# A change to a kernel

A Trainium2 kernel in Tile for eight cores. Each change is traced through the code before it is run; then its result is given, and at the end why.

## The inputs

From the reference program:

~~~python
D_MODEL = 1024
BATCH = 1
SEQ = 2048
DEPTH = 2
PLE_DIM = 256
RET_HEADS = 4
RET_HEAD_DIM = 128
SB_HEADS = 4
SB_HEAD_DIM = 128
RET_WIDTH = RET_HEADS * RET_HEAD_DIM
SB_WIDTH = SB_HEADS * SB_HEAD_DIM
EVEN_WIDTH = RET_WIDTH + SB_WIDTH
EVEN_PROJ = 4 * RET_WIDTH + 4 * SB_WIDTH
RET_CHUNK = 128
SB_BLOCK = 128
ROPE_BASE = 10000.0
RWKV_HEAD_DIM = 64
RWKV_HEADS = D_MODEL // RWKV_HEAD_DIM
DECAY_LORA = 64
ICLR_LORA = 64
VRES_LORA = 32
N_EVEN = (DEPTH + 1) // 2
N_ODD = DEPTH // 2
N_VRES = max(N_ODD - 1, 0)
RMS_EPS = 1e-6
GN_EPS = 1e-5
LNX_EPS = 64e-5
kernel_name = "hybrid_retention_stickbreak_rwkv7_ple"
_drawn_inputs = setup_float32
def setup_float32(seed: int = 0) -> dict:
    key = jax.random.key(0)
    ks = jax.random.split(key, 32)
    nrm = lambda kk, shape, s: jax.random.normal(kk, shape, jnp.float32) * s
    uni = lambda kk, shape: jax.random.uniform(kk, shape, jnp.float32)
    D = D_MODEL
    return {
        "x": nrm(ks[0], (BATCH, SEQ, D), 1.0),
        "p": nrm(ks[1], (DEPTH, BATCH, SEQ, PLE_DIM), 1.0),
        "norm_gain": 1.0 + nrm(ks[2], (DEPTH, D), 0.1),
        "final_gain": 1.0 + nrm(ks[3], (D,), 0.1),
        "ple_proj": nrm(ks[4], (DEPTH, PLE_DIM, D), PLE_DIM ** -0.5),
        "ple_gate": nrm(ks[5], (DEPTH, D, D), D ** -0.5),
        "even_w_in": nrm(ks[6], (N_EVEN, D, EVEN_PROJ), D ** -0.5),
        "even_w_out": nrm(ks[7], (N_EVEN, EVEN_WIDTH, D), EVEN_WIDTH ** -0.5),
        "ret_gn_gain": 1.0 + nrm(ks[8], (N_EVEN, RET_WIDTH), 0.1),
        "odd_mu": uni(ks[9], (N_ODD, 6, D)),
        "odd_w_in": nrm(ks[10], (N_ODD, 4, D, D), D ** -0.5),
        "odd_w_out": nrm(ks[11], (N_ODD, D, D), D ** -0.5),
        "rwkv_w0": -6.0 + 5.0 * uni(ks[12], (N_ODD, D)),
        "rwkv_w1": nrm(ks[13], (N_ODD, D, DECAY_LORA), D ** -0.5),
        "rwkv_w2": nrm(ks[14], (N_ODD, DECAY_LORA, D), 0.1 * DECAY_LORA ** -0.5),
        "rwkv_a0": nrm(ks[15], (N_ODD, D), 0.1),
        "rwkv_a1": nrm(ks[16], (N_ODD, D, ICLR_LORA), D ** -0.5),
        "rwkv_a2": nrm(ks[17], (N_ODD, ICLR_LORA, D), 0.1 * ICLR_LORA ** -0.5),
        "rwkv_v0": 1.0 + nrm(ks[18], (N_VRES, D), 0.1),
        "rwkv_v1": nrm(ks[19], (N_VRES, D, VRES_LORA), D ** -0.5),
        "rwkv_v2": nrm(ks[20], (N_VRES, VRES_LORA, D), 0.1 * VRES_LORA ** -0.5),
        "rwkv_k_k": 0.85 + nrm(ks[21], (N_ODD, D), 0.1),
        "rwkv_k_a": 1.0 + nrm(ks[22], (N_ODD, D), 0.1),
        "rwkv_r_k": nrm(ks[23], (N_ODD, RWKV_HEADS, RWKV_HEAD_DIM), 0.1),
        "rwkv_lnx_gain": 1.0 + nrm(ks[24], (N_ODD, D), 0.1),
        "rwkv_lnx_bias": nrm(ks[25], (N_ODD, D), 0.02),
    }
def setup_float32(seed=0):
    import zlib
    import numpy as np
    out = dict(_drawn_inputs(seed))
    spreads = {}
    factors = {'rwkv_w1': 8.0,
     'rwkv_w2': 8.0,
     'rwkv_a0': 3.966,
     'rwkv_a1': 3.974,
     'rwkv_a2': 4.009,
     'rwkv_lnx_bias': 8.0}
    for name, (base, spread) in spreads.items():
        noise = np.random.default_rng([zlib.crc32(name.encode()), seed]).standard_normal(out[name].shape)
        drawn = base * np.exp(spread * noise) if base else spread * noise
        out[name] = __import__('jax').numpy.asarray(drawn.astype(out[name].dtype))
    for name, factor in factors.items():
        out[name] = (out[name] * factor).astype(out[name].dtype)
    return out
def setup_inputs():
    return {k: jnp.asarray(v).astype(jnp.bfloat16) for k, v in setup_float32(0).items()}
~~~

## The kernel

This version passes the check below. Parts that the changes do not touch are left out, as marked.

~~~python
import numpy as np
import concourse.bass as bass
from concourse import mybir
from contextlib import ExitStack
BF = mybir.dt.bfloat16
F32 = mybir.dt.float32
AF = mybir.ActivationFunctionType
OP = mybir.AluOpType
PSUM = bass.MemoryType.PSUM
G8 = [list(range(8))]
def input_shard_spec():
    return {
        "ret_gn_gain": (None, ("core_a", "core_b")),
        "rwkv_lnx_gain": (None, ("core_a", "core_b", "hbm")),
    }
def _core_consts():
    out = np.zeros((8, 128, 900), np.float64)
    half = 64
    inv = (np.float32(10000.0) ** (-np.arange(half, dtype=np.float32) / np.float32(half))).astype(np.float32)
    ar = np.arange(128)
    for c in range(8):
        h, p = c // 2, c % 2
        lg = np.log(1.0 - 2.0 ** (-5.0 - h))
        for t in range(2):
            pos = (256 * c + 128 * t + ar).astype(np.float32)
            ang = (pos[:, None] * inv[None, :]).astype(np.float32).astype(np.float64)
            out[c, :, 64 * t:64 * t + 64] = np.cos(ang)
            out[c, :, 128 + 64 * t:128 + 64 * t + 64] = np.sin(ang)
            out[c, :, 256 + 64 * t:256 + 64 * t + 64] = -np.sin(ang)
        for t in range(2):
            j = 128 * t + ar[:, None]
            i = 128 * p + ar[None, :]
            m = np.where(i >= j, np.exp(np.maximum(i - j, 0) * lg), 0.0) * 128.0 ** -0.5
            out[c, :, 384 + 128 * t:512 + 128 * t] = m
            neg = np.where(j < i, 0.0, -30000.0)
            out[c, :, 640 + 128 * t:768 + 128 * t] = neg
            out[c, :, 896 + t] = np.exp((255 - 128 * t - ar) * lg) * 128.0 ** -0.5
        out[c, :, 898] = np.exp(256 * lg)
        out[c, :, 899] = 0.0 if c == 0 else 1.0
    qd = np.zeros((8, 128, 128))
    for c in range(8):
        h, p = c // 2, c % 2
        lg = np.log(1.0 - 2.0 ** (-5.0 - h))
        qd[c] = np.exp((128 * p + ar + 1) * lg)[None, :]
    return np.concatenate([out, qd], axis=2).astype(np.float32)
def _shared_consts():
    P = 128
    cols = []
    ident = np.eye(P)
    cols.append(ident)
    cols.append(np.ones((P, P)))
    cols.append(-np.ones((P, P)))
    kk = np.arange(P)
    cols.append(-(kk[:, None] >= kk[None, :]).astype(float))
    bo = np.zeros((P, P))
    bo[:64, :64] = 1
    bo[64:, 64:] = 1
    cols.append(bo)
    cols.append(bo / 64)
    cols.append(np.ones((P, P)) / 128)
    a = np.arange(64)
    s, t = a[:, None], a[None, :]
    strict = (s < t).astype(float)
    incl = (s <= t).astype(float)
    st = lambda m: np.concatenate([m, m], 0)
    cols.append(st(np.concatenate([strict, -incl], 1)))
    cols.append(st(np.concatenate([strict, incl], 1)))
    i64 = np.eye(64)
    cols.append(st(i64))
    tt, ss = a[:, None], a[None, :]
    def lvl(b):
        return ((tt // (2 * b) == ss // (2 * b)) & ((tt // b) % 2 == 1) & ((ss // b) % 2 == 0)).astype(float)
    cols.append(st(-lvl(1)))
    cols.append(st(i64 - lvl(1).T))
    for b in (2, 4, 8, 16, 32):
        cols.append(st(i64 - lvl(b)))
    return np.concatenate(cols, 1).astype(np.float32)
def kernel(tc, ins, outs):
    nc = tc.nc
    V, A, Pl, T = nc.vector, nc.scalar, nc.gpsimd, nc.tensor
    import ml_dtypes
    cc_dram = nc.inline_tensor(_core_consts(), name="core_consts")
    sc_dram = nc.inline_tensor(_shared_consts().astype(ml_dtypes.bfloat16), name="shared_consts")
    reset = np.ones((128, 2048), np.float32)
    reset[:, ::64] = 0.0
    rs_dram = nc.inline_tensor(reset.astype(ml_dtypes.bfloat16), name="reset_mask")
    out = outs[0]
    es = ExitStack()
    def flat(ap, s):
        return ap.rearrange(s)
    with es:
        cst = es.enter_context(tc.sbuf_pool(name="cst", bufs=1))
        wp = es.enter_context(tc.sbuf_pool(name="wp", bufs=1))
        act0 = es.enter_context(tc.sbuf_pool(name="act0", bufs=1))
        def open_pool(stack, name, bufs=1):
            return stack.enter_context(tc.tile_pool(name=name, bufs=bufs, reuse_waits="tile"))
        l0 = ExitStack()
        wm = open_pool(l0, "wm0")
        a0 = open_pool(l0, "a0")
        l0a = ExitStack()
        act = open_pool(l0a, "a0a")
        pid = nc.sync.partition_id()
        sc = cst.tile([128, 1664], BF, name="sc")
        nc.sync.dma_start(out=sc[:], in_=sc_dram[:, :])
        xn = act.tile([128, 3, 1024], BF, name="xn", tag="xn")
        x2 = ins["x"]
        nc.sync.dma_start(out=xn[:, 0:2, :], in_=x2[0, bass.ds(pid * 256, 256), :].rearrange("(t p) d -> p t d", p=128))
        prow = (pid * 256 + 2047) % 2048
        nc.sync.dma_start(out=xn[0:1, 2, :], in_=x2[0, bass.ds(prow, 1), :])
        vr = act.tile([16, 1024], BF, name="vr")
        V.memset(vr[:], 0.0)
        nc.scalar.dma_start(out=vr[0:2, :], in_=ins["norm_gain"][:, :])
        cc = cst.tile([128, 1028], F32, name="cc")
        nc.sync.dma_start(out=cc[:], in_=cc_dram[bass.ds(pid, 1), :, :].rearrange("a p f -> p (a f)"))
        nc.scalar.dma_start(out=vr[2:8, :], in_=ins["odd_mu"][0, :, :])
        for r, nm in ((8, "rwkv_w0"), (9, "rwkv_a0"), (10, "rwkv_k_k"), (11, "rwkv_k_a"), (13, "rwkv_lnx_bias")):
            nc.scalar.dma_start(out=vr[r:r + 1, :], in_=ins[nm][:, :])
        nc.scalar.dma_start(out=vr[12:13, :], in_=ins["rwkv_r_k"][:, :, :].rearrange("a h n -> a (h n)"))
        nc.scalar.dma_start(out=vr[14:15, 0:128], in_=ins["ret_gn_gain"][:, :])
        nc.scalar.dma_start(out=vr[15:16, 0:128], in_=ins["rwkv_lnx_gain"][:, :])
        def load_w(src, tag, n, bufs, eng, pool=None):
            t = (pool or wp).tile([128, 8, n], BF, name=tag, tag=tag, bufs=bufs)
            eng.dma_start(out=t[:], in_=src.rearrange("(k p) f -> p k f", p=128))
            return t
        win = ins["even_w_in"]
        W = {}
        order0 = (0, 1, 2, 5, 4, 6, 3, 7)
        for n, q in enumerate(order0):
            W[q] = load_w(win[0, :, 512 * q:512 * q + 512], "wb", 512, 6, nc.sync if n % 2 else nc.scalar)
        pn = act.tile([128, 2, 2, 256], BF, name="pn")
        for l in range(2):
            nc.sync.dma_start(out=pn[:, l, :, :], in_=ins["p"][l, 0, bass.ds(pid * 256, 256), :].rearrange("(t p) d -> p t d", p=128))
        pnh = act.tile([1, 256], BF, name="pnh")
        nc.sync.dma_start(out=pnh[:], in_=ins["p"][0, 0, bass.ds(prow, 1), :])
        wout0 = load_w(ins["even_w_out"][0], "wmo", 1024, 1, nc.scalar, wm)
        wgate0 = load_w(ins["ple_gate"][0], "wmg", 1024, 1, nc.sync, wm)
        wple = []
        def load_ple(l):
            t = wp.tile([128, 2, 1024], BF, name=f"wple{l}", tag="wple")
            nc.scalar.dma_start(out=t[:], in_=ins["ple_proj"][l].rearrange("(k p) f -> p k f", p=128))
            wple.append(t)
        load_ple(0)
        fgb = cst.tile([128, 1024], BF, name="fgb")
        nc.scalar.dma_start(out=fgb[:], in_=ins["final_gain"][:].partition_broadcast(128))
        ident = sc[:, 0:128]
        ones = sc[:, 128:256]
        nones = sc[:, 256:384]
# ... lines 148 to 153 left out
        I64 = sc[:, 1152:1216]
        nm1 = sc[:, 1216:1280]
        sg1T = sc[:, 1280:1344]
        sgl = [sc[:, 1344 + 64 * k:1408 + 64 * k] for k in range(5)]
        nhalf = cst.tile([128, 260], F32, name="nhalf")
        V.memset(nhalf[:], -0.5)
        epsr = cst.tile([128, 4], F32, name="epsr")
# ... lines 161 to 163 left out
        V.memset(epsr[:, 3:4], 0.0)
        mneg = cst.tile([128, 256], BF, name="mneg")
        V.tensor_copy(mneg[:], cc[:, 640:896])
        pl0 = ExitStack()
        p2 = pl0.enter_context(tc.tile_pool(name="p2", bufs=3, space=PSUM))
        p1 = pl0.enter_context(tc.tile_pool(name="p1", bufs=2, space=PSUM))
        def ps2(dt=F32):
            return p2.tile([128, 1024 if dt == F32 else 2048], dt, name="ps2", tag="ps2")
        def ps1(dt=F32):
            return p1.tile([128, 512 if dt == F32 else 1024], dt, name="ps1", tag="ps1")
        xT = a0.tile([128, 8, 258], BF, name="xT")
# ... lines 175 to 184 left out
        pv = ps1(BF)
        for k in range(8):
            T.transpose(pv[:, 16 * k:16 * k + 16], vr[:, 128 * k:128 * k + 128], sc[0:16, 0:16])
        vt = cst.tile([128, 8, 16], F32, name="vt")
        V.tensor_copy(vt[:], pv[:, 0:128].rearrange("p (k v) -> p k v", k=8))
        def rms_T(src, w, dst, gcol, sq):
            pss = ps1()
            for k in range(8):
                T.matmul(pss[:, 0:w], lhsT=ones, rhs=sq[:, k, 0:w], start=(k == 0), stop=(k == 7))
            ms = act0.tile([128, 260], F32, name="ms", tag="ms")
            V.tensor_scalar(ms[:, 0:w], pss[:, 0:w], 1.0 / 1024, 1e-6, op0=OP.mult, op1=OP.add)
            rstd = act0.tile([128, 260], F32, name="rstd", tag="rstd")
            Pl.tensor_tensor(rstd[:, 0:w], ms[:, 0:w], nhalf[:, 0:w], op=OP.pow)
            for k in range(8):
                V.scalar_tensor_tensor(dst[:, k, 0:w], src[:, k, 0:w], vt[:, k, gcol:gcol + 1], rstd[:, 0:w], op0=OP.mult, op1=OP.mult)
        sq0 = act.tile([128, 8, 258], BF, name="sq", tag="xn")
        A.activation(sq0[:, :, 0:257], xT[:, :, 0:257], AF.Square)
        hn = a0.tile([128, 8, 258], BF, name="hn", tag="hn")
        rms_T(xT, 257, hn, 0, sq0)
        sA = act.tile([128, 8, 896], BF, name="sA", tag="sA")
        rA = a0.tile([128, 8, 896], BF, name="rA", tag="rA")
        sB = act.tile([128, 8, 640], BF, name="sB", tag="sB")
        rB = a0.tile([128, 8, 640], BF, name="rB", tag="rB")
        def exchange(dst, src):
            with tc.collective(replica_groups=G8, shared_outs=[dst[:]], sems=1) as c:
                (r,) = c.sems
                n = c.remote_dma_broadcast_einops(dst[:], src[:], remote_sem=r, rearrange="R p S f -> S p R f")
                c.wait_inc(r, n, acquire=[dst[:]])
        def nat(q):
            ps = ps2()
            for t in range(2):
                for k in range(8):
                    T.matmul(ps[:, 512 * t:512 * t + 512], lhsT=hn[:, k, 128 * t:128 * t + 128], rhs=W[q][:, k, :], start=(k == 0), stop=(k == 7))
            return ps
        def rope(ps, name):
            o = act.tile([128, 2, 4, 128], BF, name=name, tag="qk")
            t1 = act.tile([128, 2, 4, 128], BF, name="t1", tag="t1")
            t2 = act.tile([128, 2, 4, 128], BF, name="t2", tag="t2")
# ... lines 223 to 231 left out
            return o
        def head_tr(src):
            ps = ps1(BF)
            for h in range(4):
                for t in range(2):
                    T.transpose(ps[:, 256 * h + 128 * t:256 * h + 128 * t + 128], src[:, t, h, :], ident)
            return ps
        def dup(buf, o, n):
            bv = buf[:].rearrange("p (h d) f -> p h d f", d=2)
            V.tensor_copy(bv[:, :, 1, o:o + n], bv[:, :, 0, o:o + n])
        def d0(buf, o, n):
            return buf[:].rearrange("p (h d) f -> p h d f", d=2)[:, :, 0, o:o + n]
        qr = rope(nat(0), "qr")
# ... lines 245 to 255 left out
        exchange(rA, sA)
        def projT(q, w, evac):
            ps = ps2()
            for h in range(4):
                for k in range(8):
                    T.matmul(ps[:, 256 * h:256 * h + 256], lhsT=W[q][:, k, 128 * h:128 * h + 128], rhs=hn[:, k, 0:256], start=(k == 0), stop=(k == 7))
            return ps
# ... lines 263 to 271 left out
        sg0 = a0.tile([128, 8, 258], BF, name="sg0", tag="sg0")
# ... lines 273 to 289 left out
        pT = act0.tile([128, 2, 2, 258], BF, name="pT")
# ... lines 291 to 296 left out
        l0b = ExitStack()
        act = open_pool(l0b, "a0b")
        sb = open_pool(l0b, "sb0", 2)
        s2 = a0.tile([128, 8, 2, 130], BF, name="s2")
        r2 = a0.tile([128, 8, 2, 130], BF, name="r2")
        V.memset(s2[:], 0.0)
        qd = act.tile([128, 8, 128], BF, name="qd")
        Pl.tensor_tensor(qd[:], rA[:, :, 0:128], cc[:, 900:1028].unsqueeze(1).broadcast_to([128, 8, 128]), op=OP.mult)
        kd = act.tile([128, 8, 2, 128], BF, name="kd")
        for t in range(2):
            V.tensor_scalar(kd[:, :, t, :], rA[:, :, 384 + 128 * t:512 + 128 * t], cc[:, 896 + t:897 + t], None, op0=OP.mult)
        sm = act.tile([128, 8, 2, 128], BF, name="sm")
# ... lines 309 to 320 left out
        Sf = act.tile([128, 7, 128], F32, name="Sf")
# ... lines 322 to 326 left out
        Sb = act.tile([128, 7, 128], BF, name="Sb")
# ... lines 328 to 335 left out
        o16 = act.tile([128, 1024], BF, name="o16")
# ... lines 337 to 340 left out
        od = act.tile([128, 1024], BF, name="od")
        V.tensor_tensor(od[:], o16[:], pm[:], op=OP.subtract)
        osq = act.tile([128, 1024], BF, name="osq")
# ... lines 344 to 347 left out
        orl = act.tile([128, 1024], F32, name="orl")
        A.activation(orl[:], pvv[:], AF.Ln, bias=epsr[:, 0:1])
        orr = orl
        A.activation(orr[:], orl[:], AF.Exp, scale=-0.5)
        V.scalar_tensor_tensor(s2[:, :, 0, 0:128], od[:].rearrange("p (i f) -> p i f", i=8), vt[:, 0, 14:15], orr[:].rearrange("p (i f) -> p i f", i=8), op0=OP.mult, op1=OP.mult)
        zero = cst.tile([128, 512], BF, name="zero")
        V.memset(zero[:], 0.0)
        oacc = [ps1(), ps1()]
        for hf in range(2):
            T.matmul(oacc[hf][:], lhsT=zero[:, 0:128], rhs=zero[:], start=True, stop=False, skip_group_check=True)
        R = act.tile([128, 2, 512], BF, name="R")
        V.memset(R[:], 0.0)
        for J in range(7, -1, -1):
            for hf in (1, 0):
# ... lines 362 to 375 left out
                e1 = sb.tile([128, 2, 512], F32, name="e1", tag="e1")
# ... lines 377 to 379 left out
                sp = sb.tile([128, 2, 512], BF, name="sp", tag="sp")
# ... lines 381 to 386 left out
                w = sb.tile([128, 2, 512], BF, name="w", tag="w")
# ... lines 388 to 393 left out
        for hf in range(2):
# ... lines 395 to 404 left out
        mx = act.tile([128, 8, 258], BF, name="mx", tag="mx")
# ... lines 406 to 411 left out
        h1 = act.tile([128, 8, 258], F32, name="h1", tag="h1")
        h1b = act.tile([128, 8, 258], BF, name="h1b", tag="h1b")
        def pairT(w, rhs, kk, wd, f):
            ps = ps2()
            psv = ps[:].rearrange("p (a f) -> p a f", a=2)
            for a in range(2):
                for k in range(kk):
                    T.matmul(psv[:, a, 0:wd], lhsT=w[:, k, 128 * (f + a):128 * (f + a) + 128], rhs=rhs(k), start=(k == 0), stop=(k == kk - 1))
            return psv
# ... lines 421 to 424 left out
        sgg = act.tile([128, 8, 258], BF, name="sgg", tag="sgg")
        h2 = act0.tile([128, 8, 258], F32, name="h2", tag="h2")
        sq1 = act.tile([128, 8, 258], BF, name="sq", tag="sq")
# ... lines 428 to 434 left out
        W1 = {}
        owin = ins["odd_w_in"]
        for n, (q, hf) in enumerate([(1, 0), (1, 1), (2, 0), (2, 1), (0, 0), (0, 1), (3, 0), (3, 1)]):
            W1[q, hf] = load_w(owin[0, q, :, 512 * hf:512 * hf + 512], "wb", 512, 6, nc.sync if n % 2 else nc.scalar)
        lw1 = wp.tile([128, 8, 128], BF, name="lw1")
        nc.sync.dma_start(out=lw1[:, :, 0:64], in_=ins["rwkv_w1"][0].rearrange("(k p) f -> p k f", p=128))
        nc.sync.dma_start(out=lw1[:, :, 64:128], in_=ins["rwkv_a1"][0].rearrange("(k p) f -> p k f", p=128))
        lw2 = wp.tile([64, 2, 1024], BF, name="lw2")
        nc.sync.dma_start(out=lw2[:, 0, :], in_=ins["rwkv_w2"][0])
        nc.sync.dma_start(out=lw2[:, 1, :], in_=ins["rwkv_a2"][0])
        load_ple(1)
        hn1 = act0.tile([128, 8, 258], BF, name="hn1", tag="hn1")
# ... lines 447 to 454 left out
        xx = act.tile([128, 8, 256], BF, name="xx")
        V.tensor_tensor(xx[:, :, 1:256], hn1[:, :, 0:255], hn1[:, :, 1:256], op=OP.subtract)
        V.tensor_tensor(xx[:, :, 0:1], hn1[:, :, 256:257], hn1[:, :, 0:1], op=OP.subtract)
        def lerp(pi):
            xs = act.tile([128, 8, 256], BF, name="xs", tag="xs", bufs=2)
            for k in range(8):
                V.scalar_tensor_tensor(xs[:, k, :], xx[:, k, :], vt[:, k, 2 + pi:3 + pi], hn1[:, k, 0:256], op0=OP.mult, op1=OP.add)
            return xs
        big = {}
        def buf(nm, dt=BF, tag=None, pool=None):
            t = (pool or act).tile([128, 8, 256], dt, name=nm, tag=tag or nm)
            big[nm] = t
            return t
# ... lines 468 to 471 left out
        tw = act.tile([64, 256], BF, name="tw")
# ... lines 473 to 477 left out
        ta = act.tile([64, 256], BF, name="ta")
# ... lines 479 to 493 left out
        rsm = act.tile([128, 2048], BF, name="rsm", tag="ksm")
        nc.sync.dma_start(out=rsm[:], in_=rs_dram[:, :])
# ... lines 496 to 499 left out
        sC = act.tile([128, 8, 1296], BF, name="sC")
        rC = a1s.tile([128, 8, 1296], BF, name="rC")
        scf = act.tile([128, 8, 8], F32, name="scf")
# ... lines 503 to 509 left out
        Pl.tensor_tensor(gx[:], gc[:], ld[:], op=OP.subtract)
        def proj1(pi, q):
            xs = lerp(pi)
            r = []
            for hf in range(2):
                ps = ps2()
                for a in range(4):
                    for k in range(8):
                        T.matmul(ps[:, 256 * a:256 * a + 256], lhsT=W1[q, hf][:, k, 128 * a:128 * a + 128], rhs=xs[:, k, :], start=(k == 0), stop=(k == 7))
                r.append(ps)
            return r
        hv = lambda t, hf: t[:, 4 * hf:4 * hf + 4, :]
        p4 = lambda ps: ps[:].rearrange("p (a f) -> p a f", a=4)
        omka = cst.tile([128, 8], F32, name="omka")
# ... lines 524 to 534 left out
        f1 = act.tile([128, 2, 8, 256], BF, name="f1", tag="F1")
        kkT, ksq = f1[:, 0], f1[:, 1]
        f2 = act.tile([128, 2, 8, 256], BF, name="f2", tag="F2")
        kT, rkn = f2[:, 0], f2[:, 1]
        for hf, ps in enumerate(proj1(1, 1)):
# ... lines 540 to 544 left out
        V.tensor_tensor(ksq, kkT, kkT, op=OP.mult)
        for hf in range(2):
# ... lines 547 to 549 left out
            ksm = act.tile([128, 1024], F32, name="ksm", tag="ksm", bufs=1)
# ... lines 551 to 553 left out
        V.tensor_tensor(kkT, kkT, rkn, op=OP.mult)
# ... lines 555 to 558 left out
        for hf, ps in enumerate(proj1(2, 2)):
            A.copy(hv(vT, hf), p4(ps))
        for hf in range(2):
# ... lines 562 to 567 left out
        for hf, ps in enumerate(proj1(0, 0)):
# ... lines 569 to 572 left out
        for hf, ps in enumerate(proj1(3, 3)):
# ... lines 574 to 578 left out
        for hf in range(2):
# ... lines 580 to 585 left out
        pl0.close()
        l1a.close()
        l1b = ExitStack()
        wm = open_pool(l1b, "wm1")
        wout1 = load_w(ins["odd_w_out"][0], "wmo", 1024, 1, nc.scalar, wm)
        wgate1 = load_w(ins["ple_gate"][1], "wmg", 1024, 1, nc.sync, wm)
        act = a1s
        pl1 = ExitStack()
        p2 = pl1.enter_context(tc.tile_pool(name="q2", bufs=2, space=PSUM))
        p1 = pl1.enter_context(tc.tile_pool(name="q1", bufs=4, space=PSUM))
        l1c = ExitStack()
        sc2 = open_pool(l1c, "sc2", 2)
        rcf = act.tile([128, 8, 8], F32, name="rcf")
        V.tensor_tensor(rcf[:], rC[:, :, 1280:1288], rC[:, :, 1288:1296], op=OP.add)
        dcy = act.tile([128, 33], F32, name="dcy")
        grf = act.tile([128, 33], F32, name="grf")
# ... lines 602 to 605 left out
        s4 = wm.tile([128, 8, 256], BF, name="s4")
        r4 = wm.tile([128, 8, 256], BF, name="r4")
        Sst = act.tile([128, 33, 64], BF, name="Sst")
        V.memset(Sst[:, 0, :], 0.0)
        def mk(nm, w, dt=BF, bufs=2):
            return sc2.tile([128, w], dt, name=nm, tag=nm, bufs=bufs)
        b8 = lambda m, w: m.unsqueeze(1).broadcast_to([128, 8, w])
        qs = [(h, j, c) for j in range(4) for h in range(2) for c in range(2)]
        for g in range(4):
            def rv(h, j, off, lo, n):
                return rC[64 * h:64 * h + 64, 2 * g + j // 2, off + 128 * (j % 2) + lo:off + 128 * (j % 2) + lo + n]
            def vn(c, j, h):
                o = 1024 + 128 * (j % 2) + 64 * h
                return rC[64 * c:64 * c + 64, 2 * g + j // 2, o:o + 64]
            def kr2(h, j, c):
                o = 128 * (j % 2) + 64 * c
                return rC[64 * h:64 * h + 64, 2 * g + j // 2, 0:512].rearrange("p (a t) -> p a t", a=2)[:, :, o:o + 64]
            hj = lambda h, j: 4 * h + j
# ... lines 624 to 631 left out
            AM = mk("AM", 1024)
            BM = mk("BM", 1024)
# ... lines 634 to 637 left out
            psC = ps2()
# ... lines 639 to 641 left out
            IAT = mk("IAT", 512)
            q8 = lambda t: t[:].rearrange("p (q t) -> p q t", q=8)
            Pl.tensor_tensor(q8(IAT), AMv[:, :, 0, :], b8(I64, 64), op=OP.add)
            TX = mk("TX", 1024)
# ... lines 646 to 648 left out
            Pl.tensor_tensor(TXv[:, 0], q8(t0), b8(I64, 64), op=OP.add)
            V.tensor_tensor(TXv[:, 1], q8(IAT), b8(sg1T, 64), op=OP.mult)
            ptr = ps2(BF)
# ... lines 652 to 656 left out
            RHS = mk("RHS", 1024)
# ... lines 658 to 663 left out
            for li in range(5):
                px = ps1()
# ... lines 666 to 670 left out
                pt2 = ps2()
# ... lines 672 to 677 left out
                TX = mk("TX", 1024)
# ... lines 679 to 682 left out
            pz = ps1()
# ... lines 684 to 688 left out
            pw2 = ps2()
# ... lines 690 to 693 left out
            WU = mk("WU", 1024)
            A.copy(WU[:], pw2[:])
            pp = ps2()
# ... lines 697 to 708 left out
            PT = mk("PT", 512)
            cj = lambda t: t[:].rearrange("p (c j f) -> p c j f", c=2, j=4)
# ... lines 711 to 717 left out
            QD = mk("QD", 512, F32)
            dv = dcy[:, 8 * g:8 * g + 8].rearrange("p (j c) -> p c j", c=2).unsqueeze(3).broadcast_to([128, 2, 4, 64])
            V.tensor_tensor(cj(QD), pqv[:, :, 0], dv, op=OP.mult)
            YI = mk("YI", 512)
            A.copy(cj(YI), pqv[:, :, 1])
            pcn = ps1()
# ... lines 724 to 731 left out
            py = ps1()
# ... lines 733 to 741 left out
            pmn = ps1()
# ... lines 743 to 747 left out
            pvr = ps1()
# ... lines 749 to 754 left out
        exchange(r4, s4)
# ... lines 756 to 767 left out
        fo = act.tile([128, 2, 1024], BF, name="fo")
        fall = act.tile([128, 8, 1024], BF, name="fall0")
        fall1 = act.tile([128, 8, 1024], BF, name="fall1")
        for t in range(2):
# ... lines 772 to 775 left out
            gt = act.tile([128, 1024], F32, name=f"gt{t}", tag="gt")
# ... lines 777 to 787 left out
            ss = act.tile([128, 2], F32, name=f"ss{t}")
            junk = act.tile([128, 1024], BF, name=f"junk{t}", tag="junk")
            A.activation(junk[:], h4[:], AF.Square, accum_out=ss[:, 0:1])
            V.tensor_scalar(ss[:, 0:1], ss[:, 0:1], 1.0 / 1024, 1e-6, op0=OP.mult, op1=OP.add)
            Pl.tensor_tensor(ss[:, 1:2], ss[:, 0:1], nhalf[:, 0:1], op=OP.pow)
# ... lines 793 to 805 left out
~~~

## The check

Each version is built for the chip and then run in the instruction-level simulator with its race detector on. The run must end, and the outputs must be finite and agree with the reference within bounds. A version can fail by a data race, a semaphore race, a deadlock, NaN or inf, wrong values, a read of memory that it has not written, or a refusal by the build. The simulator fills memory that was never written with NaN and refuses most reads of bytes that still belong to an earlier tile. Tile gives a tile its slot at its first write; tiles of one tag take their slots in the order in which the code first writes them, while other ready work may be reordered; a deadlock over slots is found when the kernel is built.

## Change 1, to the kernel above

~~~diff
--- before.py
+++ after.py
@@ -100,48 +100,53 @@
         l0a = ExitStack()
         act = open_pool(l0a, "a0a")
         pid = nc.sync.partition_id()
-        sc = cst.tile([128, 1664], BF, name="sc")
-        nc.sync.dma_start(out=sc[:], in_=sc_dram[:, :])
+        ms_pre = ExitStack()
+        ms_pre.enter_context(tc.manual_schedule(engines={mybir.EngineType.Activation, mybir.EngineType.SP}))
+        A.preload_act_table_set("natural_log_exp_and_others")
+        vr0 = act.tile([2, 1024], BF, name="vr0")
+        nc.scalar.dma_start(out=vr0[:], in_=ins["norm_gain"][:, :])
         xn = act.tile([128, 3, 1024], BF, name="xn", tag="xn")
         x2 = ins["x"]
         nc.sync.dma_start(out=xn[:, 0:2, :], in_=x2[0, bass.ds(pid * 256, 256), :].rearrange("(t p) d -> p t d", p=128))
         prow = (pid * 256 + 2047) % 2048
         nc.sync.dma_start(out=xn[0:1, 2, :], in_=x2[0, bass.ds(prow, 1), :])
+        sc = cst.tile([128, 1664], BF, name="sc")
+        nc.scalar.dma_start(out=sc[:], in_=sc_dram[:, :])
         vr = act.tile([16, 1024], BF, name="vr")
         V.memset(vr[:], 0.0)
-        nc.scalar.dma_start(out=vr[0:2, :], in_=ins["norm_gain"][:, :])
-        cc = cst.tile([128, 1028], F32, name="cc")
-        nc.sync.dma_start(out=cc[:], in_=cc_dram[bass.ds(pid, 1), :, :].rearrange("a p f -> p (a f)"))
-        nc.scalar.dma_start(out=vr[2:8, :], in_=ins["odd_mu"][0, :, :])
+        Pl.dma_start(out=vr[2:8, :], in_=ins["odd_mu"][0, :, :])
         for r, nm in ((8, "rwkv_w0"), (9, "rwkv_a0"), (10, "rwkv_k_k"), (11, "rwkv_k_a"), (13, "rwkv_lnx_bias")):
-            nc.scalar.dma_start(out=vr[r:r + 1, :], in_=ins[nm][:, :])
-        nc.scalar.dma_start(out=vr[12:13, :], in_=ins["rwkv_r_k"][:, :, :].rearrange("a h n -> a (h n)"))
-        nc.scalar.dma_start(out=vr[14:15, 0:128], in_=ins["ret_gn_gain"][:, :])
-        nc.scalar.dma_start(out=vr[15:16, 0:128], in_=ins["rwkv_lnx_gain"][:, :])
+            Pl.dma_start(out=vr[r:r + 1, :], in_=ins[nm][:, :])
+        Pl.dma_start(out=vr[12:13, :], in_=ins["rwkv_r_k"][:, :, :].rearrange("a h n -> a (h n)"))
+        Pl.dma_start(out=vr[14:15, 0:128], in_=ins["ret_gn_gain"][:, :])
+        Pl.dma_start(out=vr[15:16, 0:128], in_=ins["rwkv_lnx_gain"][:, :])
         def load_w(src, tag, n, bufs, eng, pool=None):
             t = (pool or wp).tile([128, 8, n], BF, name=tag, tag=tag, bufs=bufs)
             eng.dma_start(out=t[:], in_=src.rearrange("(k p) f -> p k f", p=128))
             return t
         win = ins["even_w_in"]
         W = {}
+        cc = cst.tile([128, 1028], F32, name="cc")
         order0 = (0, 1, 2, 5, 4, 6, 3, 7)
+        pn = act.tile([128, 2, 2, 256], BF, name="pn")
+        pnh = act.tile([1, 256], BF, name="pnh")
         for n, q in enumerate(order0):
-            W[q] = load_w(win[0, :, 512 * q:512 * q + 512], "wb", 512, 6, nc.sync if n % 2 else nc.scalar)
-        pn = act.tile([128, 2, 2, 256], BF, name="pn")
-        for l in range(2):
-            nc.sync.dma_start(out=pn[:, l, :, :], in_=ins["p"][l, 0, bass.ds(pid * 256, 256), :].rearrange("(t p) d -> p t d", p=128))
-        pnh = act.tile([1, 256], BF, name="pnh")
-        nc.sync.dma_start(out=pnh[:], in_=ins["p"][0, 0, bass.ds(prow, 1), :])
-        wout0 = load_w(ins["even_w_out"][0], "wmo", 1024, 1, nc.scalar, wm)
+            W[q] = load_w(win[0, :, 512 * q:512 * q + 512], "wb", 512, 6, nc.sync)
+            if n == 0:
+                nc.sync.dma_start(out=cc[:], in_=cc_dram[bass.ds(pid, 1), :, :].rearrange("a p f -> p (a f)"))
+            if n == 5:
+                for l in range(2):
+                    nc.sync.dma_start(out=pn[:, l, :, :], in_=ins["p"][l, 0, bass.ds(pid * 256, 256), :].rearrange("(t p) d -> p t d", p=128))
+                nc.sync.dma_start(out=pnh[:], in_=ins["p"][0, 0, bass.ds(prow, 1), :])
+        wout0 = load_w(ins["even_w_out"][0], "wmo", 1024, 1, nc.sync, wm)
         wgate0 = load_w(ins["ple_gate"][0], "wmg", 1024, 1, nc.sync, wm)
         wple = []
         def load_ple(l):
             t = wp.tile([128, 2, 1024], BF, name=f"wple{l}", tag="wple")
-            nc.scalar.dma_start(out=t[:], in_=ins["ple_proj"][l].rearrange("(k p) f -> p k f", p=128))
+            nc.sync.dma_start(out=t[:], in_=ins["ple_proj"][l].rearrange("(k p) f -> p k f", p=128))
             wple.append(t)
         load_ple(0)
         fgb = cst.tile([128, 1024], BF, name="fgb")
-        nc.scalar.dma_start(out=fgb[:], in_=ins["final_gain"][:].partition_broadcast(128))
         ident = sc[:, 0:128]
         ones = sc[:, 128:256]
         nones = sc[:, 256:384]
@@ -155,13 +160,11 @@
         nm1 = sc[:, 1216:1280]
         sg1T = sc[:, 1280:1344]
         sgl = [sc[:, 1344 + 64 * k:1408 + 64 * k] for k in range(5)]
-        nhalf = cst.tile([128, 260], F32, name="nhalf")
-        V.memset(nhalf[:], -0.5)
         epsr = cst.tile([128, 4], F32, name="epsr")
         V.memset(epsr[:, 0:1], 1e-5)
         V.memset(epsr[:, 1:2], 64e-5)
         V.memset(epsr[:, 2:3], float(10.0 * np.log(2.0)))
-        V.memset(epsr[:, 3:4], 0.0)
+        V.memset(epsr[:, 3:4], 1e-6)
         mneg = cst.tile([128, 256], BF, name="mneg")
         V.tensor_copy(mneg[:], cc[:, 640:896])
         pl0 = ExitStack()
@@ -184,23 +187,30 @@
         V.tensor_copy(xT[:, :, 256:257], ph[:, 0:8].unsqueeze(2))
         pv = ps1(BF)
         for k in range(8):
-            T.transpose(pv[:, 16 * k:16 * k + 16], vr[:, 128 * k:128 * k + 128], sc[0:16, 0:16])
-        vt = cst.tile([128, 8, 16], F32, name="vt")
-        V.tensor_copy(vt[:], pv[:, 0:128].rearrange("p (k v) -> p k v", k=8))
+            T.transpose(pv[:, 2 * k:2 * k + 2], vr0[:, 128 * k:128 * k + 128], sc[0:2, 0:2])
+        vt0 = cst.tile([128, 8, 2], F32, name="vt0")
+        V.tensor_copy(vt0[:], pv[:, 0:16].rearrange("p (k v) -> p k v", k=8))
         def rms_T(src, w, dst, gcol, sq):
             pss = ps1()
             for k in range(8):
                 T.matmul(pss[:, 0:w], lhsT=ones, rhs=sq[:, k, 0:w], start=(k == 0), stop=(k == 7))
+            for k in range(8):
+                V.tensor_scalar(dst[:, k, 0:w], src[:, k, 0:w], vt0[:, k, gcol:gcol + 1], None, op0=OP.mult)
             ms = act0.tile([128, 260], F32, name="ms", tag="ms")
-            V.tensor_scalar(ms[:, 0:w], pss[:, 0:w], 1.0 / 1024, 1e-6, op0=OP.mult, op1=OP.add)
-            rstd = act0.tile([128, 260], F32, name="rstd", tag="rstd")
-            Pl.tensor_tensor(rstd[:, 0:w], ms[:, 0:w], nhalf[:, 0:w], op=OP.pow)
-            for k in range(8):
-                V.scalar_tensor_tensor(dst[:, k, 0:w], src[:, k, 0:w], vt[:, k, gcol:gcol + 1], rstd[:, 0:w], op0=OP.mult, op1=OP.mult)
+            A.activation(ms[:, 0:w], pss[:, 0:w], AF.Ln, scale=1.0 / 1024, bias=epsr[:, 3:4])
+            rstd = act0.tile([128, 260], BF, name="rstd", tag="rstd")
+            A.activation(rstd[:, 0:w], ms[:, 0:w], AF.Exp, scale=-0.5)
+            for k in range(0, 8, 4):
+                V.tensor_tensor(dst[:, k:k + 4, 0:w], dst[:, k:k + 4, 0:w], rstd[:, 0:w].unsqueeze(1).broadcast_to([128, 4, w]), op=OP.mult)
         sq0 = act.tile([128, 8, 258], BF, name="sq", tag="xn")
         A.activation(sq0[:, :, 0:257], xT[:, :, 0:257], AF.Square)
         hn = a0.tile([128, 8, 258], BF, name="hn", tag="hn")
         rms_T(xT, 257, hn, 0, sq0)
+        pv = ps1(BF)
+        for k in range(8):
+            T.transpose(pv[:, 16 * k:16 * k + 16], vr[:, 128 * k:128 * k + 128], sc[0:16, 0:16])
+        vt = cst.tile([128, 8, 16], F32, name="vt")
+        V.tensor_copy(vt[:], pv[:, 0:128].rearrange("p (k v) -> p k v", k=8))
         sA = act.tile([128, 8, 896], BF, name="sA", tag="sA")
         rA = a0.tile([128, 8, 896], BF, name="rA", tag="rA")
         sB = act.tile([128, 8, 640], BF, name="sB", tag="sB")
@@ -294,6 +304,7 @@
             T.matmul(pph[:, k:k + 1], lhsT=pnh[0:1, 128 * k:128 * k + 128], rhs=sc[0:1, 0:1], start=True, stop=True)
         V.tensor_copy(pT[:, 0, :, 256:257], pph[:, 0:2].unsqueeze(2))
         l0a.close()
+        A.preload_act_table_set("natural_log_exp_and_others")
         l0b = ExitStack()
         act = open_pool(l0b, "a0b")
         sb = open_pool(l0b, "sb0", 2)
@@ -435,7 +446,7 @@
         W1 = {}
         owin = ins["odd_w_in"]
         for n, (q, hf) in enumerate([(1, 0), (1, 1), (2, 0), (2, 1), (0, 0), (0, 1), (3, 0), (3, 1)]):
-            W1[q, hf] = load_w(owin[0, q, :, 512 * hf:512 * hf + 512], "wb", 512, 6, nc.sync if n % 2 else nc.scalar)
+            W1[q, hf] = load_w(owin[0, q, :, 512 * hf:512 * hf + 512], "wb", 512, 6, nc.sync)
         lw1 = wp.tile([128, 8, 128], BF, name="lw1")
         nc.sync.dma_start(out=lw1[:, :, 0:64], in_=ins["rwkv_w1"][0].rearrange("(k p) f -> p k f", p=128))
         nc.sync.dma_start(out=lw1[:, :, 64:128], in_=ins["rwkv_a1"][0].rearrange("(k p) f -> p k f", p=128))
@@ -443,6 +454,7 @@
         nc.sync.dma_start(out=lw2[:, 0, :], in_=ins["rwkv_w2"][0])
         nc.sync.dma_start(out=lw2[:, 1, :], in_=ins["rwkv_a2"][0])
         load_ple(1)
+        nc.sync.dma_start(out=fgb[:], in_=ins["final_gain"][:].partition_broadcast(128))
         hn1 = act0.tile([128, 8, 258], BF, name="hn1", tag="hn1")
         rms_T(h2, 257, hn1, 1, sq1)
         V.tensor_scalar(hn1[:, :, 256:257], hn1[:, :, 256:257], cc[:, 899:900], None, op0=OP.mult)
@@ -458,7 +470,8 @@
         def lerp(pi):
             xs = act.tile([128, 8, 256], BF, name="xs", tag="xs", bufs=2)
             for k in range(8):
-                V.scalar_tensor_tensor(xs[:, k, :], xx[:, k, :], vt[:, k, 2 + pi:3 + pi], hn1[:, k, 0:256], op0=OP.mult, op1=OP.add)
+                V.tensor_scalar(xs[:, k, :], xx[:, k, :], vt[:, k, 2 + pi:3 + pi], None, op0=OP.mult)
+            V.tensor_tensor(xs[:], xs[:], hn1[:, :, 0:256], op=OP.add)
             return xs
         big = {}
         def buf(nm, dt=BF, tag=None, pool=None):
@@ -491,6 +504,7 @@
             for a in range(4):
                 A.activation(av[:, f + a, :], ps[:, 256 * a:256 * a + 256], AF.Sigmoid, bias=vt[:, f + a, 9:10])
         cdec = float(np.exp(-0.5))
+        A.preload_act_table_set("natural_log_exp_and_others")
         rsm = act.tile([128, 2048], BF, name="rsm", tag="ksm")
         nc.sync.dma_start(out=rsm[:], in_=rs_dram[:, :])
         gcum = buf("gcum", F32, "F2")
@@ -583,16 +597,18 @@
             V.tensor_tensor(hv(bv, hf), p4(ps), hv(vT, hf), op=OP.mult)
         for k in range(8):
             V.tensor_scalar(bv[:, k, :], bv[:, k, :], vt[:, k, 13:14], None, op0=OP.add)
+        A.preload_act_table_set("natural_log_exp_and_others")
+        ms_pre.close()
         pl0.close()
         l1a.close()
         l1b = ExitStack()
         wm = open_pool(l1b, "wm1")
-        wout1 = load_w(ins["odd_w_out"][0], "wmo", 1024, 1, nc.scalar, wm)
+        wout1 = load_w(ins["odd_w_out"][0], "wmo", 1024, 1, nc.sync, wm)
         wgate1 = load_w(ins["ple_gate"][1], "wmg", 1024, 1, nc.sync, wm)
         act = a1s
         pl1 = ExitStack()
-        p2 = pl1.enter_context(tc.tile_pool(name="q2", bufs=2, space=PSUM))
-        p1 = pl1.enter_context(tc.tile_pool(name="q1", bufs=4, space=PSUM))
+        p2 = pl1.enter_context(tc.tile_pool(name="q2", bufs=3, space=PSUM))
+        p1 = pl1.enter_context(tc.tile_pool(name="q1", bufs=2, space=PSUM))
         l1c = ExitStack()
         sc2 = open_pool(l1c, "sc2", 2)
         rcf = act.tile([128, 8, 8], F32, name="rcf")
@@ -610,8 +626,11 @@
         def mk(nm, w, dt=BF, bufs=2):
             return sc2.tile([128, w], dt, name=nm, tag=nm, bufs=bufs)
         b8 = lambda m, w: m.unsqueeze(1).broadcast_to([128, 8, w])
+        hj = lambda h, j: 4 * h + j
+        q8 = lambda t: t[:].rearrange("p (q t) -> p q t", q=8)
+        cj = lambda t: t[:].rearrange("p (c j f) -> p c j f", c=2, j=4)
         qs = [(h, j, c) for j in range(4) for h in range(2) for c in range(2)]
-        for g in range(4):
+        def group(g):
             def rv(h, j, off, lo, n):
                 return rC[64 * h:64 * h + 64, 2 * g + j // 2, off + 128 * (j % 2) + lo:off + 128 * (j % 2) + lo + n]
             def vn(c, j, h):
@@ -620,7 +639,6 @@
             def kr2(h, j, c):
                 o = 128 * (j % 2) + 64 * c
                 return rC[64 * h:64 * h + 64, 2 * g + j // 2, 0:512].rearrange("p (a t) -> p a t", a=2)[:, :, o:o + 64]
-            hj = lambda h, j: 4 * h + j
             psA = ps2()
             psB = ps2()
             for (h, j, c) in qs:
@@ -635,19 +653,20 @@
             BMv = BM[:].rearrange("p (q a t) -> p q a t", q=8, a=2)
             V.tensor_tensor(AM[:].rearrange("p (q f) -> p q f", q=8), psA[:].rearrange("p (q f) -> p q f", q=8), b8(maskA, 128), op=OP.mult)
             V.tensor_tensor(BM[:].rearrange("p (q f) -> p q f", q=8), psB[:].rearrange("p (q f) -> p q f", q=8), b8(maskB, 128), op=OP.mult)
+            yield
             psC = ps2()
             for (h, j, c) in qs:
                 o = 512 * h + 64 * j
                 T.matmul(psC[64 * c:64 * c + 64, o:o + 64], lhsT=rv(h, j, 0, 64 * c, 64), rhs=rv(h, j, 512, 64 * c, 64), start=True, stop=True)
             IAT = mk("IAT", 512)
-            q8 = lambda t: t[:].rearrange("p (q t) -> p q t", q=8)
-            Pl.tensor_tensor(q8(IAT), AMv[:, :, 0, :], b8(I64, 64), op=OP.add)
+            V.tensor_tensor(q8(IAT), AMv[:, :, 0, :], b8(I64, 64), op=OP.add)
             TX = mk("TX", 1024)
             TXv = TX[:].rearrange("p (a q t) -> p a q t", a=2, q=8)
             t0 = mk("t0", 512)
             V.tensor_tensor(t0[:].rearrange("p (h j t) -> p h j t", h=2, j=4), psC[:].rearrange("p (h j t) -> p h j t", h=2, j=8)[:, :, 0:4, :], nm1.unsqueeze(1).unsqueeze(1).broadcast_to([128, 2, 4, 64]), op=OP.mult)
-            Pl.tensor_tensor(TXv[:, 0], q8(t0), b8(I64, 64), op=OP.add)
+            V.tensor_tensor(TXv[:, 0], q8(t0), b8(I64, 64), op=OP.add)
             V.tensor_tensor(TXv[:, 1], q8(IAT), b8(sg1T, 64), op=OP.mult)
+            yield
             ptr = ps2(BF)
             for ti, off in enumerate((0, 512, 768)):
                 for j in range(4):
@@ -662,12 +681,14 @@
             kn = mk("kn", 512)
             A.copy(kn[:], ptr[:, 1024:1536])
             for li in range(5):
+                yield
                 px = ps1()
                 for (h, j, c) in qs:
                     q = hj(h, j)
                     T.matmul(px[64 * c:64 * c + 64, 64 * q:64 * q + 64], lhsT=IAT[64 * c:64 * c + 64, 64 * q:64 * q + 64], rhs=TX[64 * c:64 * c + 64, 64 * q:64 * q + 64], start=True, stop=True)
                 Xs = mk("Xs", 512)
                 V.tensor_tensor(q8(Xs), q8(px), b8(sgl[li], 64), op=OP.mult)
+                yield
                 pt2 = ps2()
                 for (h, j, c) in qs:
                     q = hj(h, j)
@@ -680,12 +701,14 @@
                     A.copy(TX[:], pt2[:])
                 else:
                     A.copy(TX[:, 512:1024], pt2[:, 512:1024])
+            yield
             pz = ps1()
             for (h, j, c) in qs:
                 q = hj(h, j)
                 rr = slice(64 * c, 64 * c + 64)
                 T.matmul(pz[rr, 64 * q:64 * q + 64], lhsT=BM[rr, 128 * q:128 * q + 64], rhs=vn(c, j, h), start=True, stop=True)
             A.copy(RHS[:].rearrange("p (q a f) -> p q a f", q=8, a=2)[:, :, 1, :], q8(pz))
+            yield
             pw2 = ps2()
             for (h, j, c) in qs:
                 q = hj(h, j)
@@ -693,6 +716,7 @@
                 T.matmul(pw2[rr, 128 * q:128 * q + 128], lhsT=TX[rr, 512 + 64 * q:576 + 64 * q], rhs=RHS[rr, 128 * q:128 * q + 128], start=True, stop=True)
             WU = mk("WU", 1024)
             A.copy(WU[:], pw2[:])
+            yield
             pp = ps2()
             pq2 = ps2()
             for (h, j, c) in qs:
@@ -706,8 +730,8 @@
                 T.matmul(pq2[hh, o:o + 64], lhsT=nb[rr, 128 * j + 64 * h:128 * j + 64 * h + 64], rhs=WU[rr, 128 * q + 64:128 * q + 128], start=False, stop=True)
                 T.matmul(pq2[hh, o + 256:o + 320], lhsT=vn(c, j, h), rhs=BM[rr, 128 * q + 64:128 * q + 128], start=True, stop=False)
                 T.matmul(pq2[hh, o + 256:o + 320], lhsT=WU[rr, 128 * q + 64:128 * q + 128], rhs=AM[rr, 128 * q + 64:128 * q + 128], start=False, stop=True)
+            yield
             PT = mk("PT", 512)
-            cj = lambda t: t[:].rearrange("p (c j f) -> p c j f", c=2, j=4)
             ppv = pp[:].rearrange("p (c a j f) -> p c a j f", c=2, a=2, j=4)
             pqv = pq2[:].rearrange("p (c a j f) -> p c a j f", c=2, a=2, j=4)
             V.tensor_tensor(cj(PT), ppv[:, :, 0], I64.unsqueeze(1).unsqueeze(1).broadcast_to([128, 2, 4, 64]), op=OP.add)
@@ -720,6 +744,7 @@
             V.tensor_tensor(cj(QD), pqv[:, :, 0], dv, op=OP.mult)
             YI = mk("YI", 512)
             A.copy(cj(YI), pqv[:, :, 1])
+            yield
             pcn = ps1()
             for j in range(4):
                 for c in range(2):
@@ -729,6 +754,8 @@
                         hh = slice(64 * h, 64 * h + 64)
                         T.matmul(pcn[hh, o:o + 64], lhsT=cj(PT)[hh, c, j, :], rhs=Sst[hh, n, :], start=True, stop=True)
                     V.scalar_tensor_tensor(Sst[:, n + 1, :], pcn[:, o:o + 64], dcy[:, n:n + 1], cj(QD)[:, c, j, :], op0=OP.mult, op1=OP.add)
+                    yield
+            yield
             py = ps1()
             for j in range(4):
                 for c in range(2):
@@ -739,12 +766,14 @@
                         T.matmul(py[hh, o:o + 64], lhsT=Sst[hh, n, :], rhs=cj(R2)[hh, c, j, :], start=True, stop=True)
             y16 = mk("y16", 512, bufs=1)
             V.tensor_tensor(y16[:], py[:], YI[:], op=OP.add)
+            yield
             pmn = ps1()
             T.matmul(pmn[:], lhsT=bones64, rhs=y16[:], start=True, stop=True)
             yd = mk("yd", 512, bufs=1)
             V.tensor_tensor(yd[:], y16[:], pmn[:], op=OP.subtract)
             ysq = mk("ysq", 512, bufs=1)
             Pl.tensor_tensor(ysq[:], yd[:], yd[:], op=OP.mult)
+            yield
             pvr = ps1()
             T.matmul(pvr[:], lhsT=bones64, rhs=ysq[:], start=True, stop=True)
             yr = mk("yr", 512, F32, 1)
@@ -752,6 +781,23 @@
             A.activation(yr[:], yr[:], AF.Exp, scale=-0.5)
             for c in range(2):
                 V.scalar_tensor_tensor(s4[:, 2 * g:2 * g + 2, :].rearrange("p r (j c f) -> p (r j) c f", j=2, c=2)[:, :, c, :], cj(yd)[:, c], vt[:, 0, 15:16], cj(yr)[:, c], op0=OP.mult, op1=OP.mult)
+        gens = [group(g) for g in range(4)]
+        live = []
+        step = 0
+        nxt = 0
+        while nxt < 4 or live:
+            if nxt < 4 and (step % 11 == 0) and len(live) < 2:
+                live.append(gens[nxt])
+                nxt += 1
+            elif not live:
+                live.append(gens[nxt])
+                nxt += 1
+            for gg in list(live):
+                try:
+                    next(gg)
+                except StopIteration:
+                    live.remove(gg)
+            step += 1
         exchange(r4, s4)
         l1c.close()
         act = open_pool(l1b, "fin")
@@ -789,7 +835,8 @@
             junk = act.tile([128, 1024], BF, name=f"junk{t}", tag="junk")
             A.activation(junk[:], h4[:], AF.Square, accum_out=ss[:, 0:1])
             V.tensor_scalar(ss[:, 0:1], ss[:, 0:1], 1.0 / 1024, 1e-6, op0=OP.mult, op1=OP.add)
-            Pl.tensor_tensor(ss[:, 1:2], ss[:, 0:1], nhalf[:, 0:1], op=OP.pow)
+            A.activation(ss[:, 1:2], ss[:, 0:1], AF.Ln)
+            A.activation(ss[:, 1:2], ss[:, 1:2], AF.Exp, scale=-0.5)
             V.scalar_tensor_tensor(fo[:, t, :], h4[:], ss[:, 1:2], fgb[:], op0=OP.mult, op1=OP.mult)
             fa = (fall, fall1)[t]
             with tc.collective(replica_groups=G8, shared_outs=[fa[:]], sems=1) as c:
~~~

### Trace

1. Hunks, in order.
 - Prologue: opens `tc.manual_schedule(engines={Activation, SP})`; new `vr0` [2,1024]; `sc` moves to the scalar queue; `vr` rows 2 to 15 move to Pool DMAs; all eight `wb` loads are now on SP, with `cc` after n=0 and `pn`/`pnh` after n=5; `wout0` and `wple` move to SP; the `fgb` load moves later.
 - Constants: `nhalf` removed; `epsr[:,3:4]` becomes 1e-6.
 - `rms_T`: `vt0` [128,8,2]; gain multiply into `dst`, Ln/Exp on ScalarE, `rstd` in BF16. `vt` is built after the first `rms_T`.
 - Table preloads are added at four points in all, counting the prologue's.
 - All `W1` loads go to SP (tag `wb`, 6 slots); `fgb` follows `load_ple(1)`.
 - `lerp`: multiply, then one add over [128,8,256].
 - `ms_pre.close()` before `pl0.close()`; `wout1` on SP; PSUM `q2` 3 and `q1` 2.
 - Scan: `group(g)` generators, at most two live; two Pool ops move to VectorE.
 - Tail: `ss` by Ln and Exp.

2. `vr0` and `vt0`. `vr0` is filled whole by one DMA before its transposes read it. Transpose k writes `pv[:, 2k:2k+2]`, two bf16 at byte 4k, so each pair is one aligned word; k=0 starts at 0, k=3 at 12, k=7 at 28, and the copy reads 16 columns. The Trainium skill's PSUM page says that aligned pairs land at their own addresses. `vt0` columns 0 and 1 are the gains used by `rms_T(...,0,...)` and `rms_T(...,1,...)`.

3. `vr` rows 0 and 1 now stay zero after the memset. Does any read need `vt` columns 0 or 1? The printed reads use column 9, columns 2 to 7 through `2 + pi`, and columns 13, 14 and 15. None of them touches the zero columns.

4. `rms_T` arithmetic. Ln(sum/1024 + 1e-6), then Exp(-0.5·), is the same reciprocal root as the removed `pow`. `dst` is written before it is read in place, over 0:w. BF16 `rstd` adds about 2^-9 relative rounding. Bias `epsr[:,3:4]` is [128,1] in SBUF, legal for ScalarE. A hidden reader of the former 0.0 there cannot be ruled out, but 1e-6 is tiny.

5. SP order in layer 0. The context names SP, so DMAs on that engine keep code order until `ms_pre.close()`. Loads n=0..5 fill the six `wb` slots. Load n=6 (q=3) waits for a release, first of q=0, by the matmuls of `nat(0)`. Those need `hn`, hence `xn` (earlier on SP), `sc` and `vr0` (scalar). `rope` may need `cc`, which is issued after n=0. `pn` and `pnh` are issued after n=5, ahead of the first wait. Load n=7 waits likewise on q=1. Behind them stand `wout0`, `wgate0` and `wple0`, whose uses come after the projections. No printed line makes `nat(0)` or `nat(1)` wait on those three, so layer 0's SP order has a way forward.

6. SP order in layer 1. The queue now reads: W1 (1,0), (1,1), (2,0), (2,1), (0,0), (0,1), (3,0), (3,1), then two `lw1` DMAs, two `lw2`, `wple1`, `fgb`, and later `rsm`. Tag `wb` has 6 slots. The first six W1 tiles take the slots that layer 0's W tiles release. The seventh, (3,0), needs one of those six W1 tiles released. Who releases one?

7. The only printed reader of `W1[q, hf]` is `proj1`, whose first call is `for hf, ps in enumerate(proj1(1, 1))`. So (3,0) waits at least for the eight-k, four-a matmul loop over `W1[1,0]`. That loop reads `xs = lerp(1)`. Does `lerp(1)` have a slot?

8. `xs` is `tag="xs", bufs=2`. The four `proj1` calls use pi 1, 2, 0, 3; `odd_mu` has six rows, so pi 4 and 5 belong to the decay and iclr paths. Those produce `tw` [64,256] and `ta` [64,256], and `av` with its Sigmoid, all written before the `proj1` calls. The lines with these two `lerp` calls are left out, but `lw1`, with `rwkv_w1` in columns 0:64 and `rwkv_a1` in 64:128, can serve only them. Thus xs#0 and xs#1 are the two LoRA operands, and `lerp(1)` is xs#2.

9. Trip by trip: xs#0 takes slot 0, xs#1 takes slot 1, and xs#2 needs one of them freed. Both are freed by matmuls that read `lw1`. `lw1` is first written by `nc.sync.dma_start(out=lw1[:, :, 0:64], ...)`, which stands on SP behind (3,0) and (3,1).

10. The cycle closes: SP holds (3,0) until `W1[1,0]` (or another W1 tile) is released; every such release needs a `proj1` matmul; the first needs xs#2; xs#2 needs a LoRA matmul; that needs `lw1`; its DMA is behind (3,0). Could xs#2 be written ahead of xs#0? No, tiles of one tag are first written in code order. Could `proj1(2, 2)` or a later call free a tile instead? Its xs is #3 or later, behind the same slots. Could SP issue `lw1` first? Before the change SP was unpinned, and (3,0) went on the scalar queue, so other ready work could pass. Now `manual_schedule` covers SP, and `ms_pre.close()` comes only after the projections.

11. Remaining places. `lerp`'s new add reads `hn1[:, :, 0:256]` and matches the old fused form apart from one rounding. PSUM: 3 two-bank tiles plus 2 one-bank tiles is 8 banks, the full 16 KiB.

12. Scan interleaving. A new generator starts at step 0, then at each step divisible by 11 if fewer than two are live, or at once if none is. `AM`, `BM` and similar tags have two slots for two live groups. `pcn` is held over eight inner yields in one of two `ps1` slots, leaving the other for `px`, `pz`. `pp` and `pq2` stay unread over one yield, and a neighbour may want two `ps2` slots of three; their readers do not depend on that neighbour's tiles, and ScalarE and SP are no longer pinned there, so no cycle shows.

13. Tail: the added Ln takes `ss` after the 1e-6 add, then Exp; `fgb` is written by SP before its read in the final multiply, if SP ever gets there.

14. Weighing: the layer-1 cycle of steps 6 to 10 rests on pinned SP order and slot counts rather than timing, so it would hold on every schedule. The one inferred element is the pair of left-out LoRA `lerp` calls. Slot deadlocks are found at build, before any value is computed. The forecast is a deadlock over `wb`, `xs` and the SP queue.

Verdict before the run: it deadlocks (chance of passing: 10 in 100).

### Result

The version deadlocked.

~~~text
concourse.bass_interp.DeadlockException: Deadlock detected!
Tile wb_1116 (needed by I-1117, InstDMACopy from kernel.py::125) is waiting for a slot of tag 'wb' (without tag= or offset=, a tile's tag is its name) of pool 'wp' (bufs=6); all of that tag's slots are held by wb_1104, wb_1106, wb_1108, wb_1110, wb_1112, wb_1114.
Tile xs_1280 (needed by I-1281, InstTensorScalarPtr from kernel.py::473) is waiting for a slot of tag 'xs' (without tag= or offset=, a tile's tag is its name) of pool 'a1a' (bufs=2); all of that tag's slots are held by xs_1166, xs_1187.
If the tiles on a line above must be live at the same time, raise bufs= for their tag or give some of them another tag.
Core 0, ins I-1119, InstDMACopy from kernel.py::125 deadlocked waiting for instruction I-1117, InstDMACopy from kernel.py::125 to start in instruction I-1119
Core 0, ins I-1121, InstDMACopy from kernel.py::451 deadlocked waiting for instruction I-1119, InstDMACopy from kernel.py::125 to start in instruction I-1121
Core 0, ins I-1122, InstDMACopy from kernel.py::452 deadlocked waiting for instruction I-1121, InstDMACopy from kernel.py::451 to start in instruction I-1122
Core 0, ins I-1124, InstDMACopy from kernel.py::454 deadlocked waiting for instruction I-1122, InstDMACopy from kernel.py::452 to start in instruction I-1124
Core 0, ins I-1125, InstDMACopy from kernel.py::455 deadlocked waiting for instruction I-1124, InstDMACopy from kernel.py::454 to start in instruction I-1125
Core 0, ins I-1127, InstDMACopy from kernel.py::146 deadlocked waiting for instruction I-1125, InstDMACopy from kernel.py::455 to start in instruction I-1127
Core 0, ins I-1128, InstDMACopy from kernel.py::457 deadlocked waiting for instruction I-1127, InstDMACopy from kernel.py::146 to start in instruction I-1128
Core 0, ins I-1177, InstMatmult from kernel.py::484 deadlocked waiting for instruction I-1121, InstDMACopy from kernel.py::451 to complete in instruction I-1177
[cut]
~~~

## Trying a fix

Steps 6 to 10 found this: `wb_1116` is (3,0), `xs_1280` is `lerp(1)`, and matmul I-1177 awaits I-1121, the `lw1` DMA behind I-1119; the message is cut. The LoRA loads must precede the seventh `wb` load on SP; more slots would only spend SBUF.

~~~diff
--- before.py
+++ after.py
@@ -446,6 +446,4 @@
         W1 = {}
         owin = ins["odd_w_in"]
-        for n, (q, hf) in enumerate([(1, 0), (1, 1), (2, 0), (2, 1), (0, 0), (0, 1), (3, 0), (3, 1)]):
-            W1[q, hf] = load_w(owin[0, q, :, 512 * hf:512 * hf + 512], "wb", 512, 6, nc.sync)
         lw1 = wp.tile([128, 8, 128], BF, name="lw1")
         nc.sync.dma_start(out=lw1[:, :, 0:64], in_=ins["rwkv_w1"][0].rearrange("(k p) f -> p k f", p=128))
@@ -454,4 +452,6 @@
         nc.sync.dma_start(out=lw2[:, 0, :], in_=ins["rwkv_w2"][0])
         nc.sync.dma_start(out=lw2[:, 1, :], in_=ins["rwkv_a2"][0])
+        for n, (q, hf) in enumerate([(1, 0), (1, 1), (2, 0), (2, 1), (0, 0), (0, 1), (3, 0), (3, 1)]):
+            W1[q, hf] = load_w(owin[0, q, :, 512 * hf:512 * hf + 512], "wb", 512, 6, nc.sync)
         load_ple(1)
         nc.sync.dma_start(out=fgb[:], in_=ins["final_gain"][:].partition_broadcast(128))
~~~

With `lw1` and `lw2` ahead of every W1 load, the LoRA matmuls can release both `xs` slots, and `proj1(1, 1)` can release W1[1,0] and W1[1,1]. SP then passes (3,0) and (3,1) and reaches `rsm`, which those matmuls do not need in any printed line. Slot counts and SBUF totals are unchanged. The remaining risk is a second fault in left-out lines or in the interleaved scan. Chance of passing: 82 in 100.

The patched version passed the check.

The pass confirms that issuing `lw1` and `lw2` first cures the fault in the check; the patched version was not run on a chip. The patch puts four LoRA DMAs ahead of the W1 loads on SP. The cause's "must precede" and "would only spend SBUF" are too strong: counted in slots alone, eight `wb` slots would also break the circle, untested, but their further 16 KiB per partition would not fit in SBUF beside the other pools. The LoRA release of `xs` rests on left-out lines.

## Why change 1 failed

Under `manual_schedule` a queue issues in code order, so a load that waits for a slot holds back each DMA behind it. None of those may be needed for releasing that slot. Before the change SP and ScalarE were not pinned, and the W1 loads alternated between the two queues: (3,0) went to the scalar queue, and the `lw1` DMAs were not bound behind it or behind (3,1) on SP.

On a chip. The build stops while the instructions are being ordered, so no program exists and nothing reaches a chip.

The trace in hindsight. Steps 6 to 10 decided it and hold. Step 8 inferred the two LoRA `lerp` calls from left-out lines; the message and the passing run agree with it. Step 5, on layer 0, also rested partly on left-out lines, among them `rope`; the reported `wb` wait is at the layer 1 loads. The build of the failing version stopped before the values of steps 11 to 13 or the slots of the interleaved scan could be tested. The patched version keeps those parts of the change and passes, so no second fault shows there in the check. Step 12 counts one yield too many for `pcn`, whose last read comes before the eighth inner yield; the verdict does not rest on it.

To carry over. When a DMA queue is pinned to code order and carries loads of a slot-limited tag, list what stands behind each load that must wait for a slot, and check that nothing needed to release that slot is among it.
